# A change to a kernel

A Trainium2 kernel in raw Bass. Each change is traced through the code before it is run; then its result is given, and at the end why.

## The inputs

From the reference program:

~~~python
D_MODEL = 1024
BATCH = 1
SEQ = 512
DEPTH = 1
HEAD_DIM = 64
ATTN_GROUPS = ((128, 1), (512, 4), (2048, 16))
ATTN_HEADS_PER_GROUP = 4
ATTN_HEADS = ATTN_HEADS_PER_GROUP * len(ATTN_GROUPS)
ATTN_WIDTH = ATTN_HEADS * HEAD_DIM
ATTN_OUT_WIDTH = ATTN_HEADS_PER_GROUP * HEAD_DIM
ATTN_BLOCK = 128
ROPE_THETA = 500000.0
ROPE_DIM = HEAD_DIM // 4
RWKV_HEADS = D_MODEL // HEAD_DIM
RWKV_WIDTH = RWKV_HEADS * HEAD_DIM
DECAY_LORA = 64
ICLR_LORA = 64
GATE_LORA = 128
D_FF = 4 * D_MODEL
NORM_EPS = 1e-6
GN_EPS = 64e-5
NEG_INF = -1e30
SPLITS = (ATTN_WIDTH, ATTN_WIDTH, ATTN_WIDTH,
          RWKV_WIDTH, RWKV_WIDTH, RWKV_WIDTH,
          DECAY_LORA, ICLR_LORA, GATE_LORA,
          D_MODEL, D_MODEL)
ATTN_QKV_WIDTH = 3 * ATTN_WIDTH
SHIFT_WIDTH = 3 * RWKV_WIDTH + DECAY_LORA + ICLR_LORA + GATE_LORA
IN_WIDTH = sum(SPLITS)
DEPTH_2 = 2
PLE_DIM = 256
Q_BLOCK = 128
EPS = 1e-6
MLA_HEADS = 8
MLA_Q_RANK = 256
MLA_KV_RANK = 128
MLA_NOPE = 64
MLA_ROPE = 32
def setup_inputs(seed=0):
    out = dict(first_inputs(seed))
    for name, value in second_inputs(seed + 1).items():
        if name != "x":
            out[name + "_2"] = value
    return out
def setup_inputs(seed=0):
    import zlib
    import numpy as np
    out = dict(_drawn_inputs(seed))
    spreads = {}
    factors = {'norm_ffn_pre': 3.283,
     'iclr_a0': 5.085,
     'gn_w': 3.936,
     'gn_b': 5.45,
     'g_q_lora_2': 8.0,
     'g_kv_lora_2': 6.906,
     'g_mla_q_2': 8.0,
     'g_mla_k_2': 8.0,
     'g_diff_q_2': 4.142,
     'g_diff_k_2': 4.327,
     'lam_q1_2': 3.19,
     'lam_q2_2': 8.0,
     'lam_k2_2': 4.911,
     'g_win_q_2': 8.0,
     'g_win_k_2': 8.0,
     'conv_b_2': 4.649,
     'g_ple_in_2': 5.987}
    for name, (base, spread) in spreads.items():
        noise = np.random.default_rng([zlib.crc32(name.encode()), seed]).standard_normal(out[name].shape)
        drawn = base * np.exp(spread * noise) if base else spread * noise
        out[name] = jnp.asarray(drawn.astype(out[name].dtype))
    for name, factor in factors.items():
        out[name] = (out[name] * factor).astype(out[name].dtype)
    return out
~~~

## The kernel

This version passes the check below. Parts that the changes do not touch are left out, as marked.

~~~python
from contextlib import ExitStack
import numpy as np
import concourse.bass as bass
from concourse import mybir
F32 = mybir.dt.float32
F32R = mybir.dt.float32r
I32 = mybir.dt.int32
ALU = mybir.AluOpType
ACT = mybir.ActivationFunctionType
AX = mybir.AxisListType.X
P = 128
T = 512
NQ = T // P
D = 1024
KD = D // P
# ... lines 16 to 22 stand in the diff
AW = AH * HD
GH = 4
# ... lines 25 to 30 left out
MH, NOPE, ROPE, MV = 8, 64, 32, 64
MQ = NOPE + ROPE
QR, KVR = 256, 128
DH, DV = 4, 128
WH, WKV = 8, 2
BW = 512
# ... lines 37 to 44 stand in the diff
G_DIFF = (4, 2, 1, 1)
G_WIN = (3, 3, 1, 1)
# ... lines 47 to 54 left out
def tile_of(name, layer, row, col, rows=P, cols=P, at_row=0, at_col=0):
    return (name, layer, row, rows, col, cols, at_row, at_col)
def weight_plan():
    plan = []
    def mat(tag, name, layer, col, k=KD, row=0):
        for t in range(k):
            plan.append((tag, [tile_of(name, layer, row + t * P, col)]))
    def four(tag, tiles, k=KD):
        assert len(tiles) == 4
        for t in range(k):
            for name, layer, col in tiles:
                plan.append((tag, [tile_of(name, layer, t * P, col)]))
# ... lines 67 to 76 stand in the diff
    for t in range(KD):
        for n in range(4):
            plan.append(("v4", [tile_of("w_in", 0, t * P, 2 * AW + n * P)]))
# ... lines 80 to 87 stand in the diff
    for j in range(KD):
        plan.append(("w2", [tile_of("decay_w2", 0, 0, j * P, rows=LORA)]))
        plan.append(("a2", [tile_of("iclr_a2", 0, 0, j * P, rows=LORA, at_row=LORA)]))
# ... lines 91 to 114 left out
    for l in range(LAYERS):
# ... lines 116 to 120 left out
        c0 = QR + KVR + ROPE
# ... lines 122 to 125 left out
        for half in range(2):
# ... lines 127 to 138 left out
        def branch(b):
            for n in range(KD):
                for t in range(BW // P):
# ... lines 142 to 148 stand in the diff
        gate(1, 0, KD)
        branch(1)
# ... lines 151 to 186 left out
    at, n = {}, 0
    for name, cols in [("c", 8), ("ada_b", 48), ("norm_mix_pre", 8), ("norm_mix_post", 8), ("norm_ffn_pre", 8),
                       ("norm_ffn_post", 8), ("shift_mu", 26), ("decay_w0", 8), ("iclr_a0", 8), ("k_k", 8),
                       ("k_a", 8), ("r_k", 8), ("gn_w", 8), ("gn_b", 8)]:
        at[name] = n
        n += cols
    for name, cols in [("g_mix_2", 8), ("g_q_lora_2", 2), ("g_kv_lora_2", 1), ("g_mla_q_2", 1), ("g_mla_k_2", 1),
                       ("g_diff_q_2", 1), ("g_diff_k_2", 1), ("lam_q1_2", 1), ("lam_k1_2", 1), ("lam_q2_2", 1),
                       ("lam_k2_2", 1), ("g_diff_out_2", 1), ("g_win_q_2", 1), ("g_win_k_2", 1), ("win_sink_2", 8),
                       ("g_ffn_2", 8), ("conv_w_2", 66), ("conv_b_2", 22), ("g_ple_2", 8), ("g_ple_in_2", 8)]:
# ... lines 197 to 204 left out
M_NEAR, M_MOD4, M_MOD16, M_BAND, M_END = 0, 256, 768, 1280, 1664
# ... lines 206 to 208 left out
    row, col = i[:, None], i[None, :]
# ... lines 210 to 241 left out
    for at, d in ((M_MOD4, 4), (M_MOD16, 16)):
# ... lines 243 to 246 left out
class Signals:
    def __init__(self, nc, ctx):
        self.nc, self.ctx, self.of = nc, ctx, {}
    def __getitem__(self, name):
        if name not in self.of:
            self.of[name] = self.ctx.enter_context(self.nc.semaphore(name))
        return self.of[name]
class Counts:
    def __init__(self, eng, sem, step):
        self.eng, self.sem, self.last = eng, sem, step
        self.raised, self.seen = {}, {}
        self.turn = None
    def value(self, name, count):
        per = self.turn[1].get(name, 0) if self.turn else 0
        return count + self.turn[0] * per if per else count
    def up(self, name):
        self.raised[name] = self.raised.get(name, 0) + 1
        self.last = name
        return 1
    def own(self):
        return self.value(self.last, self.raised[self.last])
    def due(self, name, n=1):
        self.seen[name] = self.seen.get(name, 0) + n
        return self.value(name, self.seen[name])
# ... lines 271 to 274 left out
        self.counts, self.n, self.per = counts, n, per
# ... lines 276 to 293 left out
class Buffers:
    def __init__(self, nc, ctx, ncols, cols):
        def sb(name, shape, dt=F32):
            return ctx.enter_context(nc.sbuf_tensor(name, shape, dt))
        self.cols = cols
        self.raw = sb("raw", [P, RAW, TILES * P])
# ... lines 300 to 302 left out
        self.h_hi, self.h_lo = sb("h_hi", [P, KD, T], F32R), sb("h_lo", [P, KD, T], F32R)
        with nc.sbuf_tensor("plain", [P, 2 * KD + 8, T], F32) as plain:
            self.plain = plain
# ... lines 306 to 312 stand in the diff
        self.mod = sb("mod", [P, 6 * KD])
        self.col = sb("col", [P, 192])
        self.posi = sb("posi", [P, NQ], I32)
        self.arena = sb("arena", [P, ARENA * T])
        self.posrow_i = self.arena[:, 44 * T:45 * T].bitcast(I32)
        self.psum = {"a": ctx.enter_context(nc.psum_tensor("psum_a", [P, BANKS, T], F32)),
                     "d": ctx.enter_context(nc.psum_tensor("psum_d", [P, BANKS, T], F32))}
        c = self.const
        self.ident, self.ones = c[:, C_IDENT:C_IDENT + P], c[:, C_ONES:C_ONES + P]
        self.pair = c[:, C_PAIR:C_PAIR + P]
        self.zero = c[:, C_LOW1 + P - 1:C_LOW1 + P]
        self.eps, self.gn_eps = c[:, C_INV + 2:C_INV + 3], c[:, C_INV + 3:C_INV + 4]
        ar, art = self.ar, self.art
        self.A_Q, self.A_K = art(0, 6), art(6, 6)
        self.A_V = ar(12, 6).rearrange("p (q n) -> p q n", q=NQ)
        self.A_O = ar(18, 2)[:, 0:NQ * 256].rearrange("p (q n) -> p q n", q=NQ)
# ... lines 329 to 339 stand in the diff
        (self.R_R, self.R_K, self.R_V, self.R_T, self.R_SW, self.R_AA, self.R_CUM, self.R_KK) = (
            ar(4 + n) for n in range(8))
# ... lines 342 to 365 left out
    def ar(self, at, n=1, width=None):
        w = width if width is not None else n * T
        return self.arena[:, at * T:at * T + w]
# ... lines 369 to 371 left out
        at = (self.cols[name] if l is None else self.cols[name, l]) + k
        return self.par[:, at:at + 1]
    def pcs(self, name, n, l=None):
        at = self.cols[name] if l is None else self.cols[name, l]
        return self.par[:, at:at + n]
# ... lines 377 to 379 left out
        self.std, self.inv = b.ar(base + 3), b.ar(base + 4)
# ... lines 381 to 383 left out
        self.ring, self.n, self.ps, self.full, self.free = ring, n, ps, full, free
class Pe(Counts):
    def __init__(self, eng, sem, b, plan):
        super().__init__(eng, sem, "pe_step")
        self.b, self.plan, self.at, self.old_block = b, plan, 0, False
        self.opened = {"a": 0, "d": 0}
        self.input = self.output = None
    def tile(self, ring):
        n = self.opened[ring]
        self.opened[ring] += 1
        return Tile(ring, n, self.b.psum[ring][:, n % BANKS], self.sem["full_" + ring], self.sem["free_" + ring])
# ... lines 395 to 398 left out
    def new_block(self):
        return self.at % TILES == 0
    def take(self, tag, n=1):
        t = self.at
        assert all(self.plan[t + i][0] == tag for i in range(n)), (tag, self.plan[t][0], t)
        assert t // TILES == (t + n - 1) // TILES
        if t % TILES == 0:
            self.old_block = t > 0
        s, c0 = (t // TILES) % SPLIT, (t % TILES) * P
        self.at = t + n
        return self.b.w_hi[:, s, c0:c0 + n * P], self.b.w_lo[:, s, c0:c0 + n * P]
    def done_with_block(self):
        was, self.old_block = self.old_block, False
        return was
# ... lines 413 to 416 left out
def pe_product(pe, dst, tag, hi, lo, k, ready, part=None):
# ... lines 418 to 421 left out
            pe.eng.wait_ge(pe.sem["w_ready"], pe.due("w_ready"))
        wh, wl = pe.take(tag)
        m = pe.eng.matmul(dst, wh, hi(t), start=t == 0, stop=False)
        if pe.done_with_block():
            m.then_inc(pe.sem["w_used"], pe.up("w_used"))
        pe.eng.matmul(dst, wh, lo(t), start=False, stop=False)
# ... lines 428 to 430 left out
    tl = pe.tile(ring)
# ... lines 432 to 434 left out
def pe_four(pe, ring, tag, act, ready, k=KD):
    tiles = [pe.tile(ring) for _ in range(4)]
    pe.eng.wait_ge(tiles[-1].free, pe.emptied(tiles[-1]))
    for t in range(k):
        pe.eng.wait_ge(pe.sem[ready], pe.due(ready))
        for tl in tiles:
            if pe.new_block():
                pe.eng.wait_ge(pe.sem["w_ready"], pe.due("w_ready"))
            wh, wl = pe.take(tag)
            m = pe.eng.matmul(tl.ps, wh, act[0](t), start=t == 0, stop=False)
            if pe.done_with_block():
                m.then_inc(pe.sem["w_used"], pe.up("w_used"))
# ... lines 447 to 451 left out
def pe_tokens(pe, ring, tag, n, act, k=KD):
    tiles = [pe.tile(ring) for _ in range(NQ)]
    pe.eng.wait_ge(tiles[-1].free, pe.emptied(tiles[-1]))
    for t in range(k):
        if pe.new_block():
            pe.eng.wait_ge(pe.sem["w_ready"], pe.due("w_ready"))
        wh, wl = pe.take(tag, n)
# ... lines 459 to 463 left out
                m.then_inc(pe.sem["w_used"], pe.up("w_used"))
# ... lines 465 to 469 left out
def pe_plain(pe, ring, lhsT, rhs):
    tl = pe.tile(ring)
    pe.eng.wait_ge(tl.free, pe.emptied(tl))
    pe.eng.matmul(tl.ps[0:lhsT.shape[1], 0:rhs.shape[1]], lhsT, rhs, start=True, stop=True)\
        .then_inc(tl.full, pe.up("full_" + ring))
    return tl
def pe_sums(pe, src, w, which):
    tl = pe.tile("a")
# ... lines 478 to 482 left out
    tl = pe.tile("d")
# ... lines 484 to 490 left out
def pe_norm(pe, N):
    pe.eng.wait_ge(pe.sem["sum_ready"], pe.due("sum_ready"))
    pe_sums(pe, N.acc, 1, pe.b.ones[:, 0:1])
    pe.eng.wait_ge(pe.sem["norm_inv"], pe.due("norm_inv"))
    pe_spread(pe, pe.b.col[:, 188:192], 1, P)
def pe_norm_sums(pe, N):
    pe.eng.wait_ge(pe.sem["sum_ready"], pe.due("sum_ready"))
    pe_sums(pe, N.acc, 1, pe.b.ones[:, 0:1])
def pe_norm_spread(pe):
    pe.eng.wait_ge(pe.sem["norm_inv"], pe.due("norm_inv"))
    pe_spread(pe, pe.b.col[:, 188:192], 1, P)
def pe_turned(pe, srcs):
    tl = pe.tile("a")
# ... lines 504 to 508 left out
def pe_gate(pe, n=1):
    for _ in range(n):
        pe_features(pe, "a", "gate2", of(pe.b.h_hi, pe.b.h_lo))
def gates_at(s, n_units, gates):
# ... lines 513 to 522 stand in the diff
            u = units[s - lag]
            pe.eng.wait_ge(pe.sem[u.ready], pe.due(u.ready))
            if u.ready == "p_ready":
                pe.seen["e_done"] += 2
            blocks = [u.e[:, k * P:(k + 1) * P] for k in range(len(u.v))]
            for k in range(0, len(blocks), 4):
                turned[s - lag] = pe_turned(pe, blocks[k:k + 4])
        if 0 <= s - lag - 1 < n_units and units[s - lag - 1].v:
            u = units[s - lag - 1]
            pe.eng.wait_ge(turned[s - lag - 1].free, pe.taken(turned[s - lag - 1]))
            tl = pe.tile("d")
            pe.eng.wait_ge(tl.free, pe.emptied(tl))
            for k, v in enumerate(u.v):
                m = pe.eng.matmul(tl.ps[:, 0:u.width], u.pt[:, k * P:(k + 1) * P], v, start=k == 0,
                                  stop=k == len(u.v) - 1)
            m.then_inc(tl.full, pe.up("full_d"))
        if late:
            late(s)
    return tl
class Unit:
    def __init__(self, scores, v, width, s, e, pt, o, ready="e_done", masks=None, dist=None, slope=0.0, sink=None,
                 neg_lam=None):
        self.scores, self.v, self.width, self.s, self.e, self.pt, self.o = scores, v, width, s, e, pt, o
        self.ready, self.masks, self.dist, self.slope, self.sink, self.neg_lam = ready, masks, dist, slope, sink, neg_lam
def units_1(b):
    units = []
    for n in range(GH * NQ):
        h, i = n // NQ, n % NQ
        scores, v, masks = [], [], []
        for head, k0, m0 in heads_of_first_block(i, h):
            p0, t = head % 2 * HD, head // 2
            scores.append((b.A_Q[p0:p0 + HD, t, i * P:(i + 1) * P], b.A_K[p0:p0 + HD, t, k0 * P:(i + 1) * P]))
            masks.append(b.MASKS[:, m0:m0 + (i + 1 - k0) * P])
            v += [b.A_V[:, kt, head * HD:(head + 1) * HD] for kt in range(k0, i + 1)]
        w = len(v) * P
        units.append(Unit(scores, v, HD, b.A_S[:, n % 2, 0:w], b.A_E[:, n % 2, 0:w], b.A_P[:, n % 2, 0:w],
                          masks=masks, o=b.A_O[:, i, h * HD:(h + 1) * HD]))
    return units
def units_mla(b, half):
    units = []
# ... lines 563 to 570 left out
def units_diff(b, neg_lam):
    units = []
    for h in range(DH):
# ... lines 574 to 580 stand in the diff
                                  dist=dist, slope=SLOPES[WH + h], neg_lam=neg_lam,
                                  o=b.L_O[:, i, h * DV:(h + 1) * DV]))
    return units
def units_win(b, l):
    units = []
# ... lines 586 to 605 left out
def win_heads(b, l):
    r = slice(0, P)
    return [(b.L_Q[:, n], b.col[:, 142:143], r) for n in range(4)] + \
# ... lines 609 to 632 stand in the diff
        if pe.new_block():
            pe.eng.wait_ge(pe.sem["w_ready"], pe.due("w_ready"))
# ... lines 635 to 660 left out
    b, eng = pe.b, pe.eng
# ... lines 662 to 665 left out
    for src in (b.R_V, b.R_BH, b.R_KH):
# ... lines 667 to 669 left out
        tl = pe.tile("d")
# ... lines 671 to 675 left out
        tl = pe.tile("d")
# ... lines 677 to 684 left out
        tl = pe.tile("d")
# ... lines 686 to 719 left out
        tl = pe.tile("a")
# ... lines 721 to 727 left out
        tl = pe.tile("a")
# ... lines 729 to 739 left out
        tl = pe.tile("d")
# ... lines 741 to 749 left out
    b, N = pe.b, pe.b.NH
# ... lines 751 to 785 left out
    for half in range(2):
# ... lines 787 to 792 left out
        pe_attention(pe, units_mla(b, half), LAG_MLA, extra=lambda s: pe_gate(pe, gates_at(s, 16, G_MLA[2] * half)))
# ... lines 794 to 801 left out
    pe_attention(pe, units_diff(b, None), LAG_DIFF, extra=lambda s: pe_gate(pe, gates_at(s, 32, G_DIFF[1])))
# ... lines 803 to 809 left out
    pe_attention(pe, units_win(b, l), LAG_WIN, extra=lambda s: pe_gate(pe, gates_at(s, 32, G_WIN[1])))
# ... lines 811 to 824 left out
    def up(n_hidden):
        for n in range(2 * n_hidden):
            pe_features(pe, "a", "gate_up", H)
# ... lines 828 to 836 left out
    at, opened = pe.at, dict(pe.opened)
    with pe.loop(turns, w_ready=24, w_used=24, full_a=16, full_d=16, hid_lo=8):
        for half in range(2):
# ... lines 840 to 842 left out
    last = len(hidden_group(NG2 - 1))
# ... lines 844 to 850 left out
def pe_program(eng, sig, b, plan):
    pe = Pe(eng, sig, b, plan)
    H, O = of(b.h_hi, b.h_lo), of(b.o_hi, b.o_lo)
# ... lines 854 to 868 stand in the diff
        tl = pe_plain(pe, "d", b.const[:, C_PERM1:C_PERM1 + P], (b.A_Q if n < 6 else b.A_K)[:, n % 6])
# ... lines 870 to 884 stand in the diff
        pe_turned(pe, [b.A_O[:, q, f * P:(f + 1) * P] for q in range(NQ)])
# ... lines 886 to 889 left out
    for slot in range(12):
# ... lines 891 to 906 left out
    def up():
        for n in range(4):
            pe_features(pe, "a", "up1", H)
# ... lines 910 to 915 left out
    at, opened = pe.at, dict(pe.opened)
    with pe.loop(turns, w_ready=16, w_used=16, full_a=8, full_d=16, hid_lo=8):
        for half in range(2):
# ... lines 919 to 933 left out
    def bank(self):
        self.n += 1
        return self.b.psum["a"][:, (self.n - 1) % BANKS]
def act_squares(a, N, k, src, src_ready=None):
# ... lines 938 to 949 left out
        .then_inc(a.sem["free_a"], a.up("free_a"))
    a.eng.wait_ge(a.sem[a.last], a.own())
    a.eng.sem_inc(a.sem["std"], a.up("std"))
def act_norm(a, N, k, src, width, dst=None, bias=None, src_ready=None):
    act_squares(a, N, k, src, src_ready)
    act_root(a, width)
    if dst:
        act_scaled(a, N, range(k), dst, bias)
def act_scaled(a, N, ts, dst, bias=None):
# ... lines 959 to 970 left out
    a.eng.activation(a.b.R_U[:, n % 2, 1:], a.bank(), ACT.Copy).then_inc(a.sem["free_a"], a.up("free_a"))
# ... lines 972 to 977 left out
    a.eng.activation(b.R_SW, a.bank(), ACT.Sigmoid, bias=b.pc("decay_w0", j))\
        .then_inc(a.sem["free_a"], a.up("free_a"))
    a.eng.wait_ge(a.sem["full_a"], a.due("full_a"))
    a.eng.wait_ge(a.sem[a.last], a.own())
    a.eng.activation(b.R_AA, a.bank(), ACT.Sigmoid, bias=b.pc("iclr_a0", j)).then_inc(a.sem["free_a"], a.up("free_a"))
# ... lines 983 to 1003 left out
    a.eng.activation(b.R_KK, b.R_K, ACT.Square, scale=b.pc("k_k", j)).then_inc(a.sem["kk_sq"], a.up("kk_sq"))
# ... lines 1005 to 1009 left out
    a.eng.activation(b.R_SW, a.bank(), ACT.Sqrt).then_inc(a.sem["free_a"], a.up("free_a"))
# ... lines 1011 to 1019 left out
            .then_inc(a.sem["free_a"], a.up("free_a"))
# ... lines 1021 to 1034 left out
            a.eng.activation(b.R_WU[:, s], a.bank()[:, 0:P], ACT.Copy).then_inc(a.sem["free_a"], a.up("free_a"))
# ... lines 1036 to 1046 left out
    a.eng.activation(b.R_STD, a.bank(), ACT.Sqrt, bias=b.gn_eps, scale=1.0 / HD)\
        .then_inc(a.sem["free_a"], a.up("free_a"))
# ... lines 1049 to 1062 left out
        a.eng.activation(b.L_GATE[a.gate], a.bank(), ACT.Copy).then_inc(a.sem["free_a"], a.up("free_a"))
# ... lines 1064 to 1071 left out
def act_attention(a, units, lag=2, gates=0):
    n_units = len(units)
# ... lines 1074 to 1090 left out
                    .then_inc(a.sem["free_a"], a.up("free_a"))
def act_head_norms(a, heads, lhs_width, gates=0):
    b, N = a.b, a.b.NH
# ... lines 1094 to 1109 left out
                .then_inc(a.sem["free_a"], a.up("free_a"))
# ... lines 1111 to 1113 left out
def act_turned(a, gain=None):
# ... lines 1115 to 1118 left out
            .then_inc(a.sem["free_a"], a.up("free_a"))
# ... lines 1120 to 1130 left out
        a.eng.activation(slots[:, n % 2], a.bank(), ACT.Sigmoid).then_inc(a.sem["free_a"], a.up("free_a"))
# ... lines 1132 to 1259 left out
def act_program(eng, sig, b, ins):
    a = Act(eng, sig, b)
    eng.sem_inc(sig["free_a"], BANKS)
# ... lines 1263 to 1281 stand in the diff
        a.eng.activation((b.A_Q if n < 6 else b.A_K)[:, n % 6], a.bank(), ACT.Copy, scale=HD ** -0.5 if n < 6 else 1.0)\
            .then_inc(a.sem["free_a"], a.up("free_a"))
    for w0, w in ((0, 512), (512, 256)):
        for q in range(NQ):
            a.eng.wait_ge(a.sem["full_a"], a.due("full_a"))
            a.eng.wait_ge(a.sem[a.last], a.own())
            a.eng.activation(b.A_V[:, q, w0:w0 + w], a.bank()[:, 0:w], ACT.Copy)\
                .then_inc(a.sem["free_a"], a.up("free_a"))
    us = columns(units_1(b), b)
    act_attention(a, us)
    for f in range(2):
        a.eng.wait_ge(a.sem["full_a"], a.due("full_a"))
        a.eng.wait_ge(a.sem[a.last], a.own())
        a.eng.activation(b.A_T[:, f], a.bank(), ACT.Copy).then_inc(a.sem["free_a"], a.up("free_a"))
# ... lines 1296 to 1369 left out
def columns(units, b):
    for n, u in enumerate(units):
        c = 32 + 2 * (n % 32)
        u.top, u.neg, u.sum = b.col[:, 120 + n % 4:121 + n % 4], b.col[:, c:c + 1], b.col[:, c + 1:c + 2]
        u.inv, u.sunk = b.col[:, 124 + n % 4:125 + n % 4], b.col[:, 128 + n % 8:129 + n % 8]
    return units
class Dve(Counts):
# ... lines 1377 to 1379 left out
    def bank(self):
        self.n += 1
# ... lines 1382 to 1390 stand in the diff
        v.eng.wait_ge(v.sem["sq"], v.due("sq"))
        name = "sum_ready" if t == k - 1 else "sq_used"
# ... lines 1393 to 1401 left out
def dve_spread(v):
    v.eng.wait_ge(v.sem["full_d"], v.due("full_d"))
    return v.bank()
# ... lines 1405 to 1412 stand in the diff
            v.eng.scalar_tensor_tensor(N.tmp[:, t % 4], src(t), gain(t), inv, ALU.mult, ALU.mult)\
                .then_inc(v.sem["scaled"], v.up("scaled"))
            if t == k - 1:
                dve_spread_used(v)
        if t:
            v.eng.wait_ge(v.sem["act_hi"], v.due("act_hi"))
            y, high = N.tmp[:, (t - 1) % 4], hi(t - 1).bitcast(F32)
            if bias:
                v.eng.scalar_tensor_tensor(lo(t - 1), y, bias(t - 1), high, ALU.add, ALU.subtract)\
                    .then_inc(v.sem["act_lo"], v.up("act_lo"))
            else:
                v.eng.tensor_tensor(lo(t - 1), y, high, ALU.subtract).then_inc(v.sem["act_lo"], v.up("act_lo"))
def dve_norm_add(v, N, gain, last=None):
    b = v.b
    inv = dve_norm(v, N, KD)
# ... lines 1428 to 1436 left out
def dve_angles(v, pos, inv, quarter, tmp):
# ... lines 1438 to 1450 left out
    v.eng.tensor_scalar(n, n, 12582912.0, None, ALU.subtract).then_inc(v.sem["dve_step"], v.up("dve_step"))
# ... lines 1452 to 1457 left out
    if quarter:
        v.eng.wait_ge(v.sem[v.last], v.own())
        v.eng.tensor_scalar(r, r, float(np.pi / 2), None, ALU.add).then_inc(v.sem["dve_step"], v.up("dve_step"))
    v.eng.wait_ge(v.sem[v.last], v.own())
    v.eng.tensor_scalar(tmp[:, 3], r, 3.1415925, -3.1415925, ALU.min, ALU.max).then_inc(v.sem["angle"], v.up("angle"))
def dve_ada(v, first, last):
    b = v.b
# ... lines 1465 to 1482 stand in the diff
        v.eng.wait_ge(v.sem["wa_ready"], v.due("wa_ready"))
        for c in range(NQ):
# ... lines 1485 to 1520 left out
def dve_rwkv(v, j):
# ... lines 1522 to 1569 left out
    for k in range(1, 7):
# ... lines 1571 to 1577 left out
        for g in range(2):
            us = slice(4 * g, 4 * g + 4)
# ... lines 1580 to 1643 left out
def dve_rwkv_low(v, j):
# ... lines 1645 to 1647 left out
    v.eng.tensor_tensor(b.o_lo[:, j], b.R_O, b.o_hi[:, j].bitcast(F32), ALU.subtract)\
        .then_inc(v.sem["act_lo"], v.up("act_lo"))
# ... lines 1650 to 1656 stand in the diff
                v.eng.wait_ge(v.sem["e_done"], v.value("e_done", base + s - 1))
            parts = u.masks
            if u.dist is not None:
                bias = b.L_BIAS[:, (base + s) // 2 % 2, 0:u.s.shape[1]]
# ... lines 1661 to 1667 left out
            for m in parts:
                w = m.shape[1]
                v.eng.wait_ge(v.sem["full_d"], v.due("full_d"))
# ... lines 1671 to 1678 left out
        if 0 <= s - 2 < len(us) and us[s - 2].ready == "p_ready" and us[s - 2].v:
# ... lines 1680 to 1683 left out
            v.eng.reciprocal(u0.inv, u0.sum).then_inc(v.sem["dve_step"], v.up("dve_step"))
            v.eng.wait_ge(v.sem[v.last], v.own())
            v.eng.reciprocal(u1.inv, u1.sum).then_inc(v.sem["dve_step"], v.up("dve_step"))
            v.eng.wait_ge(v.sem[v.last], v.own())
            v.eng.tensor_tensor(u1.inv, u1.inv, u1.neg_lam, ALU.mult).then_inc(v.sem["dve_step"], v.up("dve_step"))
            v.eng.wait_ge(v.sem[v.last], v.own())
            v.eng.tensor_scalar(u1.e, u1.e, u1.inv, None, ALU.mult).then_inc(v.sem["dve_step"], v.up("dve_step"))
# ... lines 1691 to 1698 stand in the diff
                v.eng.tensor_copy(u.o, v.bank()[:, 0:u.width]).then_inc(v.sem["free_d"], v.up("free_d"))
            else:
# ... lines 1701 to 1704 left out
                v.eng.reciprocal(u.inv, u.sum).then_inc(v.sem["dve_step"], v.up("dve_step"))
                v.eng.wait_ge(v.sem["full_d"], v.due("full_d"))
                v.eng.wait_ge(v.sem[v.last], v.own())
                v.eng.tensor_scalar(u.o, v.bank()[:, 0:u.width], u.inv, None, ALU.mult)\
                    .then_inc(v.sem["free_d"], v.up("free_d"))
# ... lines 1710 to 1818 left out
def dve_layer(v, l):
# ... lines 1820 to 1914 left out
    for grp in range(groups + 1):
        if grp < groups:
            for n in hidden_group(grp):
# ... lines 1918 to 1920 left out
                if n == 3:
                    inv = dve_spread(v)
# ... lines 1923 to 1937 left out
    for n in range(KD):
# ... lines 1939 to 1943 left out
        v.eng.tensor_tensor(b.x[:, n], b.x[:, n], N.tmp[:, 0], ALU.add)\
            .then_inc(v.sem["x_final" if l == LAYERS - 1 else "x_ready"], v.up("x_final" if l == LAYERS - 1 else "x_ready"))
def dve_program(eng, sig, b):
    v = Dve(eng, sig, b)
    eng.sem_inc(sig["free_d"], BANKS)
    v.raised["free_d"] = BANKS
    gain = lambda at: (lambda t: b.col[:, at + t:at + t + 1])
    v.eng.wait_ge(v.sem["par_loaded"], v.due("par_loaded", 16))
# ... lines 1952 to 1963 stand in the diff
    v.eng.wait_ge(v.sem[v.last], v.own())
    v.eng.tensor_copy(b.col[:, 180:184], b.posi[:, :]).then_inc(v.sem["dve_step"], v.up("dve_step"))
    v.eng.wait_ge(v.sem[v.last], v.own())
    v.eng.tensor_copy(b.col[:, 184:188], b.col[:, 180:184]).then_inc(v.sem["dve_step"], v.up("dve_step"))
# ... lines 1968 to 1984 stand in the diff
        v.eng.wait_ge(v.sem[v.last], v.own())
        v.eng.tensor_tensor(b.A_T[:, n % 4], v.bank(), b.A_SN, ALU.mult).then_inc(v.sem["free_d"], v.up("free_d"))
        v.eng.wait_ge(v.sem[v.last], v.own())
        v.eng.tensor_tensor(t, t, b.A_C, ALU.mult).then_inc(v.sem["dve_step"], v.up("dve_step"))
        v.eng.wait_ge(v.sem[v.last], v.own())
# ... lines 1990 to 2000 stand in the diff
    v.eng.wait_ge(v.sem[v.last], v.own())
    v.eng.tensor_tensor(b.mod[:, 16:24], b.mod[:, 16:24], b.pcs("norm_mix_post", KD), ALU.mult)\
# ... lines 2003 to 2066 left out
    def downs(g):
        for n in range(KD):
            if g:
                v.eng.wait_ge(v.sem["full_d"], v.due("full_d"))
                v.eng.wait_ge(v.sem[v.last], v.own())
                v.eng.tensor_tensor(b.Y8[:, n], b.Y8[:, n], v.bank(), ALU.add)\
                    .then_inc(v.sem["free_d"], v.up("free_d"))
            else:
                v.eng.wait_ge(v.sem["full_d"], v.due("full_d"))
                v.eng.wait_ge(v.sem[v.last], v.own())
                v.eng.tensor_copy(b.Y8[:, n], v.bank()).then_inc(v.sem["free_d"], v.up("free_d"))
# ... lines 2078 to 2085 left out
            dve_setup(v, g)
    downs(FF1 // P // 4 - 1)
# ... lines 2088 to 2094 stand in the diff
    with ExitStack() as ctx:
# ... lines 2096 to 2117 stand in the diff
            eng.wait_ge(sig["stored"], 16 * KD)
        @block.gpsimd
        def _(eng):
            def split(i, s, used):
                eng.wait_ge(sig[f"raw_loaded{s}"], i * 16 + 16)
                if used is not None:
                    eng.wait_ge(sig["w_used"], used)
                hi, lo = b.w_hi[:, s % SPLIT], b.w_lo[:, s % SPLIT]
                if used is not None:
# ... lines 2127 to 2136 stand in the diff
                split(0, s, s - SPLIT + 1 if s >= SPLIT else None)
            with eng.Fori(1, blocks // RAW) as i:
# ... lines 2139 to 2149 left out
def pack_weights(inputs, plan):
    w = np.zeros((len(plan) // TILES, P, TILES, P), np.float32)
    for t, (_, pieces) in enumerate(plan):
        for name, layer, row, rows, col, cols, at_row, at_col in pieces:
            w[t // TILES, at_row:at_row + rows, t % TILES, at_col:at_col + cols] = \
# ... lines 2155 to 2162 stand in the diff
    def put(at, v):
        v = np.asarray(v).reshape(-1)
# ... lines 2165 to 2178 left out
def kernel(**inputs):
    import concourse.bacc as bacc
    from concourse.bass_utils import run_bass_kernel_spmd
    plan = weight_plan()
    inputs = {k: np.asarray(v) for k, v in inputs.items()}
    const, masks = constants()
# ... lines 2185 to 2198 left out
    ins = {k: nc.dram_tensor(f"in_{k}", a.shape, mybir.dt.from_np(a.dtype), kind="ExternalInput").ap()
# ... lines 2200 to 2204 left out
~~~

## The check

Each version is built for the chip and then run in the instruction-level simulator with its race detector on. The run must end, and the outputs must be finite and agree with the reference within bounds. A version can fail by a data race, a semaphore race, a deadlock, NaN or inf, wrong values, a read of memory that it has not written, or a refusal by the build. The simulator fills memory that was never written with NaN and refuses most reads of bytes that still belong to an earlier tile. The race detector takes semaphore waits and drains, with what follows from them, as order. Queue order serves between TensorE's matmuls and transposes, except in the row-tile case below; on another engine it does not order a compute instruction's write after an earlier compute instruction's read, whatever the distance. It also counts as data races, when nothing orders them, two engines on one PSUM bank and 32-partition quadrant, reads included; two matmuls from different row tiles of one tiling mode into one bank and quadrant; and two Pool instructions in which different Q7 cores both read or both write the same 16 partitions, the cores being counted from each operand's start partition. A wait on an engine's compute instruction covers its earlier compute instructions. Most reads of SBUF or PSUM bytes last written under another tensor's name are refused, padding included.

## Change 1, to the kernel above

~~~diff
--- before.py
+++ after.py
@@ -16,7 +16,6 @@
 TILES = 8
 RAW = 2
 SPLIT = 2
-PIECES = 4
 BANKS = 4
 ARENA = 45
 AH, HD = 12, 64
@@ -37,8 +36,9 @@
 FF2 = 2816
 PLE = 256
 KRV = (1, 0, 2)
-ADA_FIRST = 2 * D // T
-ADA_LOADS = 8
+ADA_N = 2 * D
+ADA_RING = 4
+ADA_BLOCK = 18
 NEG = -1e30
 FLOOR = -3.4e38
 G_MLA = (3, 3, 0, 1, 1)
@@ -67,10 +67,6 @@
     def pad():
         while len(plan) % TILES:
             plan.append(("pad", []))
-    def ada(g):
-        for t in range(KD):
-            for n in range(4):
-                plan.append(("ada", [tile_of("ada_w", 0, t * P, (4 * g + n) * P)]))
     four("qk", [("w_in", 0, n * P) for n in range(4)])
     for n in range(4, 2 * AW // P):
         mat("qk", "w_in", 0, n * P)
@@ -80,8 +76,7 @@
     for t in range(KD):
         for n in range(4, 6):
             plan.append(("v2", [tile_of("w_in", 0, t * P, 2 * AW + n * P)]))
-    for g in range(ADA_FIRST, 6 * D // T):
-        ada(g)
+    assert len(plan) == ADA_BLOCK * TILES
     r0 = 3 * AW
     mat("lora", "w_in", 0, r0 + 3 * D)
     mat("lora", "w_in", 0, r0 + 3 * D + P)
@@ -142,7 +137,9 @@
                     plan.append(("branch2", [("w_branch_2", (l, b), t * P, P, n * P, P, 0, 0)]))
         branch(0)
         for n in range(8):
-            mat("dqk", "w_in_2", l, c0 + n * P)
+            for t in range(KD):
+                plan.append(("dqk", [tile_of("w_in_2", l, t * P, c0 + n // DH * 512 + m * 256 + n % DH * HD, cols=HD, at_col=m * HD)
+                                     for m in range(2)]))
         for t in range(KD):
             for n in range(4):
                 plan.append(("dv", [tile_of("w_in_2", l, t * P, c0 + 1024 + n * P)]))
@@ -306,7 +303,6 @@
         split = sb("split", [P, 2 * KD + 8, T], F32R)
         self.o_hi, self.o_lo = split[:, 0:KD], split[:, KD:2 * KD]
         self.s_hi, self.s_lo = split[:, 2 * KD:2 * KD + 4], split[:, 2 * KD + 4:]
-        self.c_pair = sb("c_pair", [P, KD, 2], F32R)
         self.const = sb("const", [P, C_END])
         self.par = sb("par", [P, ncols])
         self.mark = sb("mark", [P, 2])
@@ -329,11 +325,9 @@
         self.A_S, self.A_E, self.A_P = (ar(a, 5).rearrange("p (s n) -> p s n", s=2) for a in (20, 25, 30))
         self.MASKS = ar(35, width=M_BAND)
         self.A_C, self.A_SN, self.A_T = ar(38), ar(39), art(40, 4)
-        self.ADA = ar(44)[0:2]
-        per = 4 * ADA_FIRST // ADA_LOADS
-        first = [ar(4 * i, 4) for i in range(4)]
-        rest = [self.plain[:, 4 * i:4 * i + 4].rearrange("p n t -> p (n t)") for i in range(ADA_LOADS - 4)]
-        self.ADA_RAW = [a.rearrange("p (n k c) -> p n k c", n=per, k=KD) for a in first + rest]
+        self.ADA = ar(43)
+        self.ADA_RAW = [ar(4 * i, 4) for i in range(KD - ADA_RING)]
+        self.ADA_RAW += [self.plain[:, 4 * i:4 * i + 4].rearrange("p n t -> p (n t)") for i in range(ADA_RING)]
         self.N0 = Norm(self, 18)
         self.R_U = ar(0, width=2 * 513).rearrange("p (s n) -> p s n", s=2)
         self.R_PB = self.arena[:, 1028:1028 + 4 * 129].rearrange("p (c n) -> p c n", c=NQ)
@@ -513,10 +507,12 @@
     return gates > 0 and s % (n_units // gates) == 1 and s // (n_units // gates) < gates
 def pe_attention(pe, units, lag=2, extra=None, late=None):
     n_units, turned, tl = len(units), {}, None
+    pair = 2 if units[0].ready == "p_ready" else 1
     for s in range(n_units + lag + 1):
-        if s < n_units:
-            for lhsT, rhs in units[s].scores:
-                pe_plain(pe, "d", lhsT, rhs)
+        if s < n_units and s % pair == 0:
+            for u in units[s:s + pair]:
+                for lhsT, rhs in u.scores:
+                    pe_plain(pe, "d", lhsT, rhs)
         if extra:
             extra(s)
         if 0 <= s - lag < n_units and units[s - lag].v:
@@ -574,7 +570,7 @@
         for i in range(NQ):
             dist = b.L_D[:, i]
             for m in range(2):
-                n, t, r = len(units), 2 * m + h // 2, slice(h % 2 * HD, h % 2 * HD + HD)
+                n, t, r = len(units), h, slice(m * HD, m * HD + HD)
                 units.append(Unit([(b.L_Q[r, t, i * P:(i + 1) * P], b.L_K[r, t])],
                                   [b.L_V[:, kt, h * DV:(h + 1) * DV] for kt in range(NQ)] if m else [], DV,
                                   b.L_S[:, n % 2], b.L_E6[:, n % 6], b.L_P[:, n // 2 % 2], ready="p_ready",
@@ -609,24 +605,27 @@
         [(b.L_K[:, n], b.pc("g_win_k_2", 0, l), r) for n in range(2)]
 def of(hi, lo, at=0):
     return (lambda t: hi[:, at + t, :]), (lambda t: lo[:, at + t, :])
-def pe_ada(pe, ks):
-    b, tl = pe.b, pe.tile("d")
+def pe_ada_chunk(pe, tl, raw, t, start, stop):
+    for g in range(ADA_N // T):
+        m = pe.eng.matmul(tl.ps[32 * g:32 * g + 32], pe.b.col[:, t:t + 1].to_broadcast([P, 32]),
+                          raw[:, g * T:(g + 1) * T], start=start, stop=stop)
+    return m
+def pe_ada(pe, q0):
+    tl = pe.tile("d")
     pe.eng.wait_ge(tl.free, pe.emptied(tl))
-    for t in ks:
-        if pe.new_block():
-            pe.eng.wait_ge(pe.sem["w_ready"], pe.due("w_ready"))
-        wh, wl = pe.take("ada", 4)
-        m = pe.eng.matmul(tl.ps[0:2], b.c_pair[:, t, :], wh, start=t == ks[0], stop=False)
-        if pe.done_with_block():
-            m.then_inc(pe.sem["w_used"], pe.up("w_used"))
-        m = pe.eng.matmul(tl.ps[0:2], b.c_pair[:, t, :], wl, start=False, stop=t == ks[-1])
+    for q in (q0, q0 + 1):
+        slot = KD - ADA_RING + q % ADA_RING
+        pe.eng.wait_ge(pe.sem[f"ada_loaded{slot}"], 16 * (2 + q // ADA_RING))
+        m = pe_ada_chunk(pe, tl, pe.b.ADA_RAW[slot], q % KD, q == q0, q == q0 + 1)
+        if q == q0:
+            m.then_inc(pe.sem["ada_used"], pe.up("ada_used"))
     m.then_inc(tl.full, pe.up("full_d"))
 def pe_ada_turn(pe):
     b, tl = pe.b, pe.tile("d")
     pe.eng.wait_ge(pe.sem["ada_rows"], pe.due("ada_rows"))
     pe.eng.wait_ge(tl.free, pe.emptied(tl))
-    for i in range(4):
-        m = pe.eng.matmul(tl.ps[:, i:i + 1], b.ADA[:, i * P:(i + 1) * P], b.ones[0:2, 0:1], start=True, stop=True)
+    for i in range(NQ):
+        m = pe.eng.transpose(tl.ps[:, i * P:(i + 1) * P], b.ADA[:, i * P:(i + 1) * P], b.ident)
     m.then_inc(tl.full, pe.up("full_d"))
 def pe_skip_pad(pe):
     while pe.at < len(pe.plan) and pe.plan[pe.at][0] == "pad":
@@ -854,15 +853,15 @@
     pe.eng.wait_ge(pe.sem["c_silu"], pe.due("c_silu"))
     tl = pe.tile("d")
     pe.eng.wait_ge(tl.free, pe.emptied(tl))
-    for g, raw in enumerate(b.ADA_RAW):
-        pe.eng.wait_ge(pe.sem[f"ada_loaded{g}"], 16)
-        for i in range(raw.shape[1]):
-            n = g * raw.shape[1] + i
-            for t in range(KD):
-                m = pe.eng.matmul(tl.ps[:, n:n + 1], raw[:, i, t], b.col[:, t:t + 1], start=t == 0, stop=t == KD - 1)
+    for t, raw in enumerate(b.ADA_RAW):
+        if t == KD - 2:
+            pe.eng.wait_ge(pe.sem["const_loaded"], pe.due("const_loaded", 16))
+            pe_norm_sums(pe, b.N0)
+        pe.eng.wait_ge(pe.sem[f"ada_loaded{t}"], 16)
+        m = pe_ada_chunk(pe, tl, raw, t, t == 0, t == KD - 1)
     m.then_inc(tl.full, pe.up("full_d"))
-    pe.eng.wait_ge(pe.sem["loaded"], pe.due("loaded", NLOAD * 16))
-    pe_norm(pe, b.N0)
+    pe_ada_turn(pe)
+    pe_norm_spread(pe)
     raws = pe_four(pe, "a", "qk", H, "act_lo") + [pe_features(pe, "a", "qk", H) for n in range(4, 12)]
     for n in range(12):
         pe.eng.wait_ge(raws[n].free, pe.taken(raws[n]))
@@ -870,15 +869,13 @@
     pe_tokens(pe, "a", "v4", 4, H)
     v = pe_tokens(pe, "a", "v2", 2, H)
     pe.eng.wait_ge(pe.sem["qk_ready"], pe.due("qk_ready"))
-    pe.eng.wait_ge(pe.sem["c_ready"], pe.due("c_ready"))
     pe.eng.wait_ge(v.free, pe.taken(v))
-    def ada(s, half=0):
-        if s < 16 and s and s % 2 == 0 and not half:
+    def ada(s):
+        if s == KD:
             pe_ada_turn(pe)
-        if s < 16:
-            k = 2 * (s % 2 * 2 + half)
-            pe_ada(pe, range(k, k + 2))
-    last = pe_attention(pe, units_1(b), extra=ada, late=lambda s: ada(s, 1))
+        if s < 2 * KD and s % 2:
+            pe_ada(pe, s - 1)
+    last = pe_attention(pe, units_1(b), extra=ada)
     pe_ada_turn(pe)
     pe.eng.wait_ge(last.free, pe.taken(last))
     for f in range(2):
@@ -1263,19 +1260,20 @@
     a.raised["free_a"] = BANKS
     eng.dma_start(b.par[:, :], ins["params"]).then_inc(sig["par_loaded"], 16)
     eng.dma_start(b.x[:, :, :], ins["x"].rearrange("(k p) t -> p k t", p=P)).then_inc(sig["x_loaded"], 16)
+    eng.dma_start(b.const[:, :], ins["const"]).then_inc(sig["const_loaded"], 16)
     for dst, src in ((b.posrow_i, ins["pos_rows"]), (b.posi[:, :], ins["pos_cols"]),
-                     (b.const[:, :], ins["const"]), (b.MASKS, ins["masks"][:, 0:M_BAND])):
+                     (b.MASKS, ins["masks"][:, 0:M_BAND])):
         eng.dma_start(dst, src).then_inc(sig["loaded"], 16)
     a.eng.wait_ge(a.sem["par_loaded"], a.due("par_loaded", 16))
     a.eng.activation(b.col[:, 0:8], b.pcs("c", KD), ACT.Sigmoid).then_inc(a.sem["sigmoid_c"], a.up("sigmoid_c"))
-    a.eng.wait_ge(a.sem["loaded"], a.due("loaded", NLOAD * 16))
+    h, hl = of(b.h_hi, b.h_lo)
+    a.eng.wait_ge(a.sem["const_loaded"], a.due("const_loaded", 16))
+    a.eng.wait_ge(a.sem["x_loaded"], a.due("x_loaded", 16))
+    act_norm(a, b.N0, KD, lambda t: b.x[:, t], D, h, bias=lambda t: b.mod[:, t:t + 1])
     for dst in (b.A_SN, b.A_C):
         a.eng.wait_ge(a.sem["angle"], a.due("angle"))
         a.eng.wait_ge(a.sem[a.last], a.own())
         a.eng.activation(dst, b.A_T[:, 3], ACT.Sin).then_inc(a.sem["sine"], a.up("sine"))
-    h, hl = of(b.h_hi, b.h_lo)
-    a.eng.wait_ge(a.sem["x_loaded"], a.due("x_loaded", 16))
-    act_norm(a, b.N0, KD, lambda t: b.x[:, t], D, h, bias=lambda t: b.mod[:, t:t + 1])
     for n in range(12):
         a.eng.wait_ge(a.sem["full_a"], a.due("full_a"))
         a.eng.wait_ge(a.sem[a.last], a.own())
@@ -1382,9 +1380,11 @@
         return self.b.psum["d"][:, (self.n - 1) % BANKS]
     def each(self, mask, n):
         return mask.unsqueeze(1).to_broadcast([P, n, mask.shape[1]])
-def dve_norm(v, N, k):
+def dve_norm(v, N, k, between=None):
     dve_sums(v, N, k)
     dve_inverse(v)
+    if between:
+        between()
     return dve_spread(v)
 def dve_sums(v, N, k):
     for t in range(k):
@@ -1405,8 +1405,8 @@
 def dve_spread_used(v):
     v.eng.wait_ge(v.sem[v.last], v.own())
     v.eng.sem_inc(v.sem["free_d"], v.up("free_d"))
-def dve_norm_split(v, N, k, src, gain, hi, lo, bias=None):
-    inv = dve_norm(v, N, k)
+def dve_norm_split(v, N, k, src, gain, hi, lo, bias=None, between=None):
+    inv = dve_norm(v, N, k, between)
     for t in range(k + 1):
         v.eng.wait_ge(v.sem[v.last], v.own())
         if t < k:
@@ -1465,18 +1465,19 @@
     v.eng.wait_ge(v.sem["full_d"], v.due("full_d"))
     v.eng.wait_ge(v.sem[v.last], v.own())
     if first:
-        v.eng.tensor_copy(b.ADA, v.bank()[0:2]).then_inc(v.sem["free_d"], v.up("free_d"))
+        v.eng.tensor_copy(b.ADA, v.bank()).then_inc(v.sem["free_d"], v.up("free_d"))
     else:
-        v.eng.tensor_tensor(b.ADA, b.ADA, v.bank()[0:2], ALU.add).then_inc(v.sem["free_d"], v.up("free_d"))
+        v.eng.tensor_tensor(b.ADA, b.ADA, v.bank(), ALU.add).then_inc(v.sem["free_d"], v.up("free_d"))
     if last:
         v.eng.wait_ge(v.sem[v.last], v.own())
         v.eng.sem_inc(v.sem["ada_rows"], v.up("ada_rows"))
-def dve_ada_turn(v, g):
-    b, at, c0 = v.b, 4 * g, v.b.cols["ada_b"] + 4 * g
+def dve_ada_turn(v, r):
+    b, n, c0 = v.b, ADA_N // P, v.b.cols["ada_b"]
     v.eng.wait_ge(v.sem["full_d"], v.due("full_d"))
     v.eng.wait_ge(v.sem[v.last], v.own())
-    v.eng.tensor_tensor(b.mod[:, at:at + 4], v.bank()[:, 0:4], b.par[:, c0:c0 + 4], ALU.add)\
-        .then_inc(v.sem["free_d"], v.up("free_d"))
+    out, bias = (t[:, at:at + n].rearrange("p (g i) -> p g i", i=NQ) for t, at in ((b.mod, r * n), (b.par, c0 + r * n)))
+    turned = v.bank().rearrange("p (i g k) -> p g i k", i=NQ, k=32)[:, :, :, 0]
+    v.eng.tensor_tensor(out, turned, bias, ALU.add).then_inc(v.sem["free_d"], v.up("free_d"))
 def dve_rwkv_input(v, j, step):
     b, n = v.b, 2 + 3 * j
     if step == 1:
@@ -1650,7 +1651,8 @@
 def dve_attention(v, us, lag=2, extra=None, late=None):
     b, eng = v.b, v.eng
     base = v.counts.get("e_done", 0)
-    for s in range(len(us) + lag + 1):
+    late_by = 1 if us[0].ready == "p_ready" else 0
+    for s in range(len(us) + lag + 1 + late_by):
         if s < len(us):
             u = us[s]
             if base + s - 1 > 0:
@@ -1691,8 +1693,8 @@
             v.eng.wait_ge(v.sem[v.last], v.own())
             v.eng.scalar_tensor_tensor(u1.e, u0.e, u0.inv, u1.e, ALU.mult, ALU.add)\
                 .then_inc(v.sem["p_ready"], v.up("p_ready"))
-        if 0 <= s - lag - 1 < len(us) and us[s - lag - 1].v:
-            u = us[s - lag - 1]
+        if 0 <= s - lag - 1 - late_by < len(us) and us[s - lag - 1 - late_by].v:
+            u = us[s - lag - 1 - late_by]
             if u.ready == "p_ready":
                 v.eng.wait_ge(v.sem["full_d"], v.due("full_d"))
                 v.eng.wait_ge(v.sem[v.last], v.own())
@@ -1952,12 +1954,17 @@
     v.eng.wait_ge(v.sem["sigmoid_c"], v.due("sigmoid_c"))
     v.eng.tensor_tensor(b.col[:, 0:8], b.col[:, 0:8], b.pcs("c", KD), ALU.mult)\
         .then_inc(v.sem["c_silu"], v.up("c_silu"))
-    v.eng.wait_ge(v.sem[v.last], v.own())
-    v.eng.tensor_copy(b.c_pair[:, :, 0], b.col[:, 0:8]).then_inc(v.sem["dve_step"], v.up("dve_step"))
-    v.eng.wait_ge(v.sem[v.last], v.own())
-    v.eng.tensor_tensor(b.c_pair[:, :, 1], b.col[:, 0:8], b.c_pair[:, :, 0].bitcast(F32), ALU.subtract)\
-        .then_inc(v.sem["c_ready"], v.up("c_ready"))
+    def modulation():
+        dve_ada(v, True, True)
+        dve_ada_turn(v, 0)
+        v.eng.wait_ge(v.sem[v.last], v.own())
+        v.eng.scalar_tensor_tensor(b.col[:, 16:24], b.mod[:, 8:16], 1.0, b.pcs("norm_mix_pre", KD), ALU.add, ALU.mult)\
+            .then_inc(v.sem["dve_step"], v.up("dve_step"))
+    h, hl = of(b.h_hi, b.h_lo)
+    v.eng.wait_ge(v.sem["x_loaded"], v.due("x_loaded", 16))
+    dve_norm_split(v, b.N0, KD, lambda t: b.x[:, t], gain(16), h, hl, bias=lambda t: b.mod[:, t:t + 1], between=modulation)
     pos = b.Y8[:, 7]
+    v.eng.wait_ge(v.sem["const_loaded"], v.due("const_loaded", 16))
     v.eng.wait_ge(v.sem["loaded"], v.due("loaded", NLOAD * 16))
     v.eng.wait_ge(v.sem[v.last], v.own())
     v.eng.tensor_copy(pos, b.posrow_i).then_inc(v.sem["dve_step"], v.up("dve_step"))
@@ -1968,17 +1975,6 @@
     for quarter in (0, 1):
         dve_angles(v, pos, b.const[:, C_INV:C_INV + 1], quarter, b.A_T)
         v.eng.wait_ge(v.sem["sine"], v.due("sine"))
-    v.eng.wait_ge(v.sem["full_d"], v.due("full_d"))
-    c0, n0 = b.cols["ada_b"], 4 * ADA_FIRST
-    v.eng.wait_ge(v.sem[v.last], v.own())
-    v.eng.tensor_tensor(b.mod[:, 0:n0], v.bank()[:, 0:n0], b.par[:, c0:c0 + n0], ALU.add)\
-        .then_inc(v.sem["free_d"], v.up("free_d"))
-    v.eng.wait_ge(v.sem[v.last], v.own())
-    v.eng.scalar_tensor_tensor(b.col[:, 16:24], b.mod[:, 8:16], 1.0, b.pcs("norm_mix_pre", KD), ALU.add, ALU.mult)\
-        .then_inc(v.sem["dve_step"], v.up("dve_step"))
-    h, hl = of(b.h_hi, b.h_lo)
-    v.eng.wait_ge(v.sem["x_loaded"], v.due("x_loaded", 16))
-    dve_norm_split(v, b.N0, KD, lambda t: b.x[:, t], gain(16), h, hl, bias=lambda t: b.mod[:, t:t + 1])
     for n in range(12):
         t = (b.A_Q if n < 6 else b.A_K)[:, n % 6]
         v.eng.wait_ge(v.sem["full_d"], v.due("full_d"))
@@ -1990,11 +1986,12 @@
         v.eng.tensor_tensor(t, t, b.A_T[:, n % 4], ALU.add)\
             .then_inc(v.sem["qk_ready" if n == 11 else "dve_step"], v.up("qk_ready" if n == 11 else "dve_step"))
     def ada(s):
-        if s and s % 2 == 0:
-            dve_ada_turn(v, ADA_FIRST + s // 2 - 1)
-        dve_ada(v, s % 2 == 0, False)
-    dve_attention(v, columns(units_1(b), b), extra=ada, late=lambda s: dve_ada(v, False, s % 2 == 1))
-    dve_ada_turn(v, ADA_FIRST + 7)
+        if s == KD:
+            dve_ada_turn(v, 1)
+        if s % 2:
+            dve_ada(v, s % KD == 1, s % KD == KD - 1)
+    dve_attention(v, columns(units_1(b), b), extra=ada)
+    dve_ada_turn(v, 2)
     v.eng.wait_ge(v.sem[v.last], v.own())
     v.eng.scalar_tensor_tensor(b.col[:, 24:32], b.mod[:, 32:40], 1.0, b.pcs("norm_ffn_pre", KD), ALU.add, ALU.mult)\
         .then_inc(v.sem["dve_step"], v.up("dve_step"))
@@ -2088,7 +2085,7 @@
     dve_norm_add(v, b.N1, lambda t: b.mod[:, 40 + t:41 + t])
     for l in range(LAYERS):
         dve_layer(v, l)
-NLOAD = 4
+NLOAD = 3
 def build(nc, ins, out, plan):
     blocks = len(plan) // TILES
     cols, ncols = param_columns()
@@ -2096,22 +2093,36 @@
         b = Buffers(nc, ctx, ncols, cols)
         sig = Signals(nc, ctx)
         for name in ([f"raw_loaded{s}" for s in range(RAW)]
-                     + [f"ada_loaded{g}" for g in range(ADA_LOADS)]
-                     + ["par_loaded", "x_loaded", "c_silu", "w_ready", "w_used", "w_high", "x_final", "stored", "loaded", "c_ready", "free_a", "free_d",
+                     + [f"ada_loaded{t}" for t in range(KD)]
+                     + ["par_loaded", "const_loaded", "x_loaded", "c_silu", "ada_used", "w_ready", "w_used", "w_high", "x_final", "stored", "loaded", "free_a", "free_d",
                         "full_a", "full_d"]):
             sig[name]
         block = ctx.enter_context(nc.Block())
         @block.sync
         def _(eng):
             w = ins["weights"]
-            for g, raw in enumerate(b.ADA_RAW):
-                eng.dma_start(raw.rearrange("p n k c -> p (n k c)"), ins["ada"][g]).then_inc(sig[f"ada_loaded{g}"], 16)
+            def load(first, last):
+                with eng.Fori(first // RAW, last // RAW) as i:
+                    for s in range(RAW):
+                        eng.wait_ge(sig["w_ready"], i * RAW + (s + 1 - RAW))
+                        eng.dma_start(b.raw[:, s], w[i * RAW + s]).then_inc(sig[f"raw_loaded{s}"], 16)
+            def modulation(first, last):
+                for q in range(first, last):
+                    if q >= ADA_RING:
+                        pairs = (q - ADA_RING) // 2
+                        eng.wait_ge(sig["ada_used"], pairs + 1 if q % 2 == 0 else min(pairs + 2, KD))
+                    slot = KD - ADA_RING + q % ADA_RING
+                    eng.dma_start(b.ADA_RAW[slot], ins["ada"][KD + q]).then_inc(sig[f"ada_loaded{slot}"], 16)
+            for t, raw in enumerate(b.ADA_RAW):
+                eng.dma_start(raw, ins["ada"][t]).then_inc(sig[f"ada_loaded{t}"], 16)
             for s in range(RAW):
                 eng.dma_start(b.raw[:, s], w[s]).then_inc(sig[f"raw_loaded{s}"], 16)
-            with eng.Fori(1, blocks // RAW) as i:
-                for s in range(RAW):
-                    eng.wait_ge(sig["w_ready"], i * RAW + (s + 1 - RAW))
-                    eng.dma_start(b.raw[:, s], w[i * RAW + s]).then_inc(sig[f"raw_loaded{s}"], 16)
+            load(RAW, ADA_BLOCK)
+            eng.wait_ge(sig["full_d"], 1)
+            modulation(0, ADA_RING)
+            load(ADA_BLOCK, ADA_BLOCK + 2 * RAW)
+            modulation(ADA_RING, 2 * KD)
+            load(ADA_BLOCK + 2 * RAW, blocks)
             for n in range(KD):
                 eng.wait_ge(sig["x_final"], n + 1)
                 eng.dma_start(out[n * P:(n + 1) * P], b.x[:, n]).then_inc(sig["stored"], 16)
@@ -2127,10 +2138,7 @@
                     eng.tensor_tensor(b.mark[:, 1:2], b.mark[:, 0:1], b.mark[:, 0:1], ALU.add)
                 eng.tensor_scalar(hi, b.raw[:, s], 1.0, 0.0, ALU.mult, ALU.add).then_inc(sig["w_high"], 1)
                 eng.wait_ge(sig["w_high"], i * RAW + s + 2)
-                for q in range(PIECES):
-                    c = slice(q * TILES * P // PIECES, (q + 1) * TILES * P // PIECES)
-                    m = eng.tensor_tensor(lo[:, c], b.raw[:, s, c], hi[:, c].bitcast(F32), ALU.subtract)
-                m.then_inc(sig["w_ready"], 1)
+                eng.tensor_tensor(lo, b.raw[:, s], hi.bitcast(F32), ALU.subtract).then_inc(sig["w_ready"], 1)
             eng.memset(b.mark[:, :], 0.0).then_inc(sig["w_high"], 1)
             eng.wait_ge(sig["w_high"], 1)
             for s in range(RAW):
@@ -2155,8 +2163,8 @@
                 inputs[name][layer][row:row + rows, col:col + cols]
     return w.reshape(len(plan) // TILES, P, TILES * P)
 def pack_ada(inputs):
-    w = inputs["ada_w"][0][:, 0:4 * ADA_FIRST * P].reshape(KD, P, ADA_LOADS, -1, P)
-    return np.ascontiguousarray(w.transpose(2, 1, 3, 0, 4)).reshape(ADA_LOADS, P, -1)
+    w = inputs["ada_w"][0].reshape(KD, P, 6 * D // ADA_N, ADA_N)
+    return np.ascontiguousarray(w.transpose(2, 0, 1, 3)).reshape(-1, P, ADA_N)
 def pack_params(inputs):
     cols, n = param_columns()
     p = np.zeros((P, n), np.float32)
~~~

### Trace

1. Hunks in order.
- Constants: `PIECES` goes; `ADA_N=2048`, `ADA_RING=4`, `ADA_BLOCK=18` come in.
- Plan: "ada" tiles removed, assert at 18 blocks, "dqk" tiles built from two 64-column halves.
- Buffers: `c_pair` gone, `ADA=ar(43)`, eight `ADA_RAW` slots of 2048 columns.
- `pe_attention`: scores issued by pairs for `p_ready` units. `units_diff`: new head placement.
- PE ada: column-tiled matmuls, `ada_used`, transposes. PE start reordered.
- ACT: `const_loaded` added, norm before sines.
- DVE: `between`, full-height `ADA`, `late_by`, modulation moved earlier.
- `NLOAD=3`. Sync queue: `load` and `modulation` interleaved. Pool: one subtract. `pack_ada`: new layout.

2. Plan length before attention. `four("qk")` gives 4*8=32 tiles, n=4..11 gives 64, "v4" gives 32, "v2" gives 16. The sum is 144 = 18*8, so the assert holds. The first "lora" tile is tile 144, the first of block 18.

3. First modulation product. Each `ADA_RAW[t]` is [128, 2048]. Group g writes `tl.ps[32*g:32*g+32]`, 512 fp32, one bank. `start=t==0` clears bits only on that quadrant, since the zero region is the bank times the written quadrants, as the Trainium skill's PSUM page states. All matmuls use K=128, so the groups differ in column tile only. Four accumulation groups in different quadrants do not disturb each other.

4. Turn. The transpose puts `ADA[32g+k, i*P+c]` at partition c, column 128i+32g+k. `"p (i g k) -> p g i k"` with k=0 feeds mod column r*16+4g+i, which stands for 512g+128i+c. `pack_ada` index r*8+t matches `ins["ada"][KD + q]`. The values line up.

5. Is the d-ring order the same on PE and DVE at the start? PE opens ada (bank 0), turn (1), spread (2), while the sums use ring "a". DVE runs `dve_sums`, `dve_inverse`, then `between` (banks 0 and 1), then `dve_spread` (2). PE issues the sums at t=6 after `sum_ready`, which DVE raises without needing `full_d`. Equal order, and no cycle here.

6. `ADA=ar(43)` is also `A_T[:,3]`. DVE writes the angles there only after `dve_ada_turn` waited `full_d` on the transposes that read ADA. The next ADA write is DVE's at s=1, after the rope work with `v.own()` waits and after `sine`. This aliasing closes with those waits.

7. Loads. `const_loaded` is raised once, to 16, and each of the three engines waits on it. `loaded` has three DMAs (48), awaited by DVE before `posrow_i`. Other users of `loaded` would be in left-out lines.

8. Ada inside attention 1. PE runs `pe_ada(pe, s-1)` at s=1,3,...,15 and a turn at s=8. DVE runs `dve_ada` at odd s, with first at 1 and 9, last at 7 and 15. `ada_rows` reaches 1 at the start, 2 at s=7, 3 at s=15; PE waits for 1, 2 and 3. These agree.

9. Ring contents. `ada_loaded4` is 16 after the first load. For q=0 PE waits 16*(2+0)=32; for q=4 it waits 48. Sync reloads q=4 after `ada_used` >= 1, q=5 after 2, q=15 after min(7,8)=7. Within `modulation` the waits can be met: q=5 needs q=2 consumed, and q=2, q=3 came with `modulation(0, ADA_RING)`. That first batch waits `full_d` >= 1, which the eighth chunk raises. What matters now is what stands on the sync queue between the two batches.

10. Sync queue, run by hand. `load(2, 18)` runs i=1..8; block j waits `w_ready` >= j-1, so block 17 waits 16. Then `full_d`, then q=0..3. Then `load(18, 22)` is Fori(9, 11):
- block 18: `w_ready` >= 18+1-2 = 17
- block 19: >= 18
- block 20: >= 20+1-2 = 19
- block 21: >= 20+2-2 = 20
Only after that does `modulation(4, 16)` issue q=4.

11. When does `w_ready` reach 20? Pool raises it once per split block, so 20 means block 19 is split. The printed call gives the rule `s - SPLIT + 1`: block j needs `w_used` >= j-1. Block 19 goes to `w_hi` slot 19%2=1, which held block 17, and needs `w_used` >= 18. The argument passed in the Fori is left out, but a smaller count would overwrite a slot whose last reads nothing signals.

12. When does `w_used` reach 18? `take` sets `old_block` when t%8==0 and t>0, so the n-th raise comes with the matmul on the first tile of block n. Tile 8 gives 1, tile 136 (block 17, in "v2") gives 17, tile 144 gives 18. Tile 144 is the first "lora" tile, issued after attention 1 and its final `pe_ada_turn`. With the "ada" tiles gone from the plan, nothing in attention takes a weight tile. So `w_used` stays at 17 throughout attention.

13. Check of block 20: split of block 18 needs `w_used` >= 17, which is met, so `w_ready` reaches 19 and block 20 loads. Block 21 is the one that stands still: its `w_ready` >= 20 needs `w_used` 18.

14. PE meanwhile. s=1 uses q=0,1; s=3 uses q=2,3; both are loaded. At s=5, `pe_ada(pe, 4)` waits `ada_loaded4` >= 48, which only the q=4 DMA can raise. That DMA stands on the sync queue behind block 21's wait. The cycle is PE at s=5 -> q=4 load -> sync at block 21 -> Pool split of block 19 -> `w_used` 18 -> PE past attention. No timing opens it: SP processes its waits in queue order, and no other engine issues q=4.

15. Remaining places. "dqk" and `units_diff`: column n%4 is head h, half m lies at partitions 64m, consistent with t=h and `slice(m*HD, ...)`. Paired scores keep the d-order if DVE delays its output by one, which `late_by` does. For unit 1 with lag L, PE issues scores 2,3 at s=2 and outputs at s=L+2; DVE takes that output at s=L+3. The left-out lines decide the gates there. The Pool subtract over [P, 1024] reads `raw` and `hi` after the `w_high` wait and is legal.

16. Weighing. The numerical rewrite and the aliasing hold in the printed lines. The wait cycle in steps 10 to 14 is met on every schedule, in attention 1 and before any later stage. The only unprinted link is Pool's `used` argument in its loop, and the printed form for the first blocks fixes its pattern. The forecast is a hang at PE's wait for the q=4 chunk.

Verdict before the run: it deadlocks (chance of passing: 4 in 100).

### Result

The version deadlocked.

~~~text
DeadlockException: Deadlock detected!
simulate(): machine quiescent with 39 timeline(s) still parked — deadlock:
  core 0 I-17000: parked on SemWait { wait: SyncWait { sync_type: semaphore, id: 123, ant_name: Some("full_a"), wait_mode: sem_ge_imm, wait_value: Some(27), wait_reg: None }, receive_overhead_ns: 4 }
  core 0 I-218: parked on SemWait { wait: SyncWait { sync_type: semaphore, id: 116, ant_name: Some("w_used"), wait_mode: sem_ge_reg, wait_value: None, wait_reg: Some("Pool_tmp_205") }, receive_overhead_ns: 35 }
  core 0 I-22257: parked on SemWait { wait: SyncWait { sync_type: semaphore, id: 124, ant_name: Some("full_d"), wait_mode: sem_ge_imm, wait_value: Some(38), wait_reg: None }, receive_overhead_ns: 11 }
  core 0 I-30608: parked on SemWait { wait: SyncWait { sync_type: semaphore, id: 115, ant_name: Some("w_ready"), wait_mode: sem_ge_reg, wait_value: None, wait_reg: Some("SP_tmp_97") }, receive_overhead_ns: 0 }
  core 0 I-942: parked on SemWait { wait: SyncWait { sync_type: semaphore, id: 106, ant_name: Some("ada_loaded4"), wait_mode: sem_ge_imm, wait_value: Some(48), wait_reg: None }, receive_overhead_ns: 29 }
[cut]
~~~

## Trying a fix

Steps 10 to 14 found this fault: I-942 is PE waiting `ada_loaded4` >= 48 for q=4, I-30608 is SP waiting `w_ready` for block 21, I-218 is Pool waiting `w_used`. Only blocks 18 and 19 may be requested before `modulation(4, 16)`; the rest must follow it.

~~~diff
--- before.py
+++ after.py
@@ -2121,7 +2121,7 @@
             eng.wait_ge(sig["full_d"], 1)
             modulation(0, ADA_RING)
-            load(ADA_BLOCK, ADA_BLOCK + 2 * RAW)
+            load(ADA_BLOCK, ADA_BLOCK + RAW)
             modulation(ADA_RING, 2 * KD)
-            load(ADA_BLOCK + 2 * RAW, blocks)
+            load(ADA_BLOCK + RAW, blocks)
             for n in range(KD):
                 eng.wait_ge(sig["x_final"], n + 1)
~~~

Block 19 now waits `w_ready` >= 18, which needs `w_used` 16 and is met before attention 1. The ring's `ada_used` waits then depend only on chunks already requested, and block 20 starts after them. Every block is still loaded once. The risk is a second fault hidden so far: the paired scores with `late_by` match DVE's order only for an even `LAG_DIFF`, and that value is not printed. Chance of passing: 80 in 100.

The patched version passed the check.

The run confirms that the wait cycle is gone and that no further fault shows in the simulator; the patched version was not run on a chip. The patch cures the fault. "Only blocks 18 and 19 may be requested" is too strict: step 13 shows that block 20 loads as well, and block 21 alone had to move. The patch gives up requesting block 20 ahead of the second modulation batch.

## Why change 1 failed

A queue performs its waits in order, so nothing behind an unmet wait is issued. Before the change the "ada" tiles stood in the weight plan, so attention itself took weights and kept raising `w_used`, and the modulation tiles used there came in the weight stream itself, with no second stream on the sync queue. A chip would hang too (not run), since the Trainium skill's "Debugging Trainium Hangs" names unsatisfiable semaphore waits as a cause.

The trace in hindsight. The forecast before the first run was right. Steps 10 to 14 decided it, and they hold. Step 11 rested on the left-out argument of Pool's loop, and step 16's "fixes its pattern" extrapolates, because with `RAW` and `SPLIT` both 2 the printed `s >= SPLIT` branch is not taken. The parked Pool wait on `w_used` supports it. Step 5 leaned on partly unprinted norm helpers. Step 15 says too broadly that the d-order is kept if DVE delays its output by one: with that delay the two orders agree only for an even lag, and `LAG_DIFF` is not printed. It left the gates of the paired differential attention open; the deadlock came earlier, and the patched version's pass settles it only for the simulator's check.

To carry over. When two load streams share one issuing queue, check for each wait ahead of a needed load that its increment comes from work not itself waiting for that load.
